# A change to a kernel

A Trainium2 kernel in raw Bass. Each change is traced through the code before it is run; then its result is given, and at the end why.

## The inputs

From the reference program:

~~~python
D_MODEL = 1024
BATCH = 1
SEQ = 512
DEPTH = 1
DEC_BATCH = 1
DEC_SEQ = 32
PAST_LEN = 128
CHUNK = 64
CONV_WIDTH = 31
D_CONV = D_MODEL
D_GMLP = D_MODEL
GMLP_CHUNK = 128
GMLP_GROUPS = 8
GMLP_GROUP_DIM = D_GMLP // GMLP_GROUPS
N_GROUPS = 4
EXPERTS_PER_GROUP = 8
N_EXPERTS = N_GROUPS * EXPERTS_PER_GROUP
TOP_K = 2
D_EXPERT = D_MODEL // 4
D_IN = 2 * D_CONV + 2 * D_GMLP + 2 * D_MODEL
EPS = 1e-6
kernel_name = "hybrid_conv_gmlp_hmoe_stream_step"
_drawn_inputs = setup_inputs
def setup_inputs(seed: int = 0) -> dict:
    key = jax.random.key(seed)
    ks = jax.random.split(key, 40)
    f32 = jnp.float32
    nrm = lambda k, shape, s: jax.random.normal(k, shape, f32) * s
    L = DEPTH
    return {
        "x_prompt": nrm(ks[0], (BATCH, SEQ, D_MODEL), 1.0),
        "x_sample": nrm(ks[1], (DEC_BATCH, DEC_SEQ, D_MODEL), 1.0),
        "cache_conv": nrm(ks[2], (L, DEC_BATCH, CONV_WIDTH - 1, D_CONV), 1.0),
        "c_prompt": nrm(ks[3], (BATCH, D_MODEL), 1.0),
        "c_sample": nrm(ks[4], (DEC_BATCH, D_MODEL), 1.0),
        "w_ada": nrm(ks[5], (L, D_MODEL, 6 * D_MODEL), 0.5 * D_MODEL ** -0.5),
        "b_ada": nrm(ks[6], (L, 6 * D_MODEL), 0.02),
        "g_norm1": 1.0 + nrm(ks[7], (L, D_MODEL), 0.02),
        "g_norm2": 1.0 + nrm(ks[8], (L, D_MODEL), 0.02),
        "w_in": nrm(ks[9], (L, D_MODEL, D_IN), D_MODEL ** -0.5),
        "b_in": nrm(ks[10], (L, D_IN), 0.02),
        "conv_w": nrm(ks[11], (L, CONV_WIDTH, D_CONV), CONV_WIDTH ** -0.5),
        "conv_b": nrm(ks[12], (L, D_CONV), 0.02),
        "ln_g": 1.0 + nrm(ks[13], (L, D_CONV), 0.02),
        "ln_b": nrm(ks[14], (L, D_CONV), 0.02),
        "w_a": nrm(ks[15], (L, D_CONV, D_MODEL), D_CONV ** -0.5),
        "v_ln_g": 1.0 + nrm(ks[16], (L, D_GMLP), 0.02),
        "v_ln_b": nrm(ks[17], (L, D_GMLP), 0.02),
        "w_s": nrm(ks[18], (L, GMLP_GROUPS, GMLP_CHUNK, GMLP_CHUNK), GMLP_CHUNK ** -0.5),
        "b_s": 1.0 + nrm(ks[19], (L, GMLP_GROUPS, GMLP_CHUNK), 0.1),
        "w_b": nrm(ks[20], (L, D_GMLP, D_MODEL), D_GMLP ** -0.5),
        "w_o": nrm(ks[21], (L, D_MODEL, D_MODEL), D_MODEL ** -0.5),
        "w_rg": nrm(ks[22], (L, D_MODEL, N_GROUPS), D_MODEL ** -0.5),
        "b_rg": nrm(ks[23], (L, N_GROUPS), 0.01),
        "w_re": nrm(ks[24], (L, D_MODEL, N_EXPERTS), D_MODEL ** -0.5),
        "b_re": nrm(ks[25], (L, N_EXPERTS), 0.01),
        "w_gate": nrm(ks[26], (L, N_EXPERTS, D_MODEL, D_EXPERT), D_MODEL ** -0.5),
        "w_up": nrm(ks[27], (L, N_EXPERTS, D_MODEL, D_EXPERT), D_MODEL ** -0.5),
        "w_down": nrm(ks[28], (L, N_EXPERTS, D_EXPERT, D_MODEL), D_EXPERT ** -0.5),
        "g_final": 1.0 + nrm(ks[29], (D_MODEL,), 0.02),
        "w_ada_f": nrm(ks[30], (D_MODEL, 2 * D_MODEL), 0.5 * D_MODEL ** -0.5),
        "b_ada_f": nrm(ks[31], (2 * D_MODEL,), 0.02),
    }
def setup_inputs(seed=0):
    import zlib
    import numpy as np
    out = dict(_drawn_inputs(seed))
    spreads = {}
    factors = {'g_norm2': 5.136,
     'b_in': 2.748,
     'conv_b': 8.0,
     'ln_g': 8.0,
     'ln_b': 8.0,
     'v_ln_g': 2.842,
     'v_ln_b': 2.873,
     'b_s': 4.05,
     'b_rg': 8.0,
     'b_re': 8.0,
     'g_final': 8.306,
     'b_ada_f': 2.812}
    for name, (base, spread) in spreads.items():
        noise = np.random.default_rng([zlib.crc32(name.encode()), seed]).standard_normal(out[name].shape)
        drawn = base * np.exp(spread * noise) if base else spread * noise
        out[name] = __import__('jax').numpy.asarray(drawn.astype(out[name].dtype))
    for name, factor in factors.items():
        out[name] = (out[name] * factor).astype(out[name].dtype)
    return out
~~~

## The kernel

This version passes the check below. Parts that the changes do not touch are left out, as marked.

~~~python
from contextlib import ExitStack
import numpy as np
import concourse.bass as bass
from concourse import mybir
F32 = mybir.dt.float32
F32R = mybir.dt.float32r
I32 = mybir.dt.int32
BF16 = mybir.dt.bfloat16
U32 = mybir.dt.uint32
ALU = mybir.AluOpType
ACT = mybir.ActivationFunctionType
AX = mybir.AxisListType.X
ds = bass.ds
P = 128
D = 1024
KT = D // P
NPROMPT, NSAMPLE = 512, 32
T = NPROMPT + NSAMPLE
TT = 5
# ... lines 20 to 26 left out
SAMPLE0 = NPROMPT + HIST
EPS = 1e-6
NG, EPG, NE = 4, 8, 32
DE = 256
# ... lines 31 to 40 stand in the diff
NMOD = 8 * D
O_X, O_H, O_A, O_C, O_S, O_U, O_V, O_W = 0, 5120, 9472, 14304, 18896, 23248, 27600, 32720
O_T = 34048
ARENA = 40912
H2_BANK = [6, 2, 4, 6, 2]
ADA1_BANK = [0, 1, 4, 5]
def build(nc, a, y_out, hist_p_out, hist_s_out, v_out):
    with ExitStack() as ctx:
        def sb(name, shape, dt=F32):
            return ctx.enter_context(nc.sbuf_tensor(name, shape, dt))
        def sem(name):
            return ctx.enter_context(nc.semaphore(name))
        PS = ctx.enter_context(nc.psum_tensor("PS", [P, 8, 512], F32))
        def split_parts(name, at, *dims):
# ... lines 55 to 57 left out
            with ExitStack() as place:
                if at:
                    place.enter_context(nc.sbuf_tensor(f"{name}_before", [P, at], F32))
# ... lines 61 to 67 left out
        def halves_of(at, n):
            with ExitStack() as place:
                place.enter_context(nc.sbuf_tensor("b3_before", [P, at], F32))
                return place.enter_context(nc.sbuf_tensor("b3", [P, n], BF16))[:, :]
# ... lines 72 to 95 left out
        before = view(O_U + 2560, P)
# ... lines 97 to 102 left out
        WG = [[view(O_A + 12288 * s + 6144 * h, KT, DE) for h in range(2)] for s in range(2)]
        WU = [[view(O_A + 12288 * s + 6144 * h + 2048, KT, DE) for h in range(2)] for s in range(2)]
        WD = [[view(O_A + 12288 * s + 6144 * h + 4096, 2, D) for h in range(2)] for s in range(2)]
# ... lines 106 to 111 left out
        hG = view(O_H + 2048, 2, KT * SLOTS)
# ... lines 113 to 115 left out
        heT = view(O_T + 2048 + 2 * DE, 2, SLOTS)
# ... lines 117 to 120 left out
        def table(*dims):
            n = 1
            for d in dims:
                n *= d
            r = view(at_w[0], *dims)
            at_w[0] += n
            return r
        ident = sb("ident", [P, P])
# ... lines 129 to 156 left out
        vsd = sb("vsd", [P, 8])
        bn = sb("bn", [P, 2, 6])
        mv = sb("mv", [P, TT, 2])
        wr = sb("wr", [P, KT, NLOG])
        brb = sb("brb", [P, NLOG])
        tokI = sb("tokI", [SLOTS, TILES], U32)
# ... lines 163 to 169 stand in the diff
        mod = nc.dram_tensor("mod", (2, NMOD), F32, kind="Internal").ap()
        h2d = nc.dram_tensor("h2d", (T, D), F32, kind="Internal").ap()
        pairs = nc.dram_tensor("pairs", (2 * T, D), F32, kind="Internal").ap()
        consts = sem("consts")
# ... lines 174 to 189 left out
        loads_begun, turns_begun, gathers_begun, scatters_begun = (sem(n) for n in ("loads_begun", "turns_begun", "gathers_begun", "scatters_begun"))
# ... lines 191 to 197 left out
        dve_step = sem("dve_step")
# ... lines 199 to 206 left out
        merged, mix_added, gated, v_var, v_sd = (sem(n) for n in ("merged", "mix_added", "gated", "v_var", "v_sd"))
        o_ps, o_drained = sem("o_ps"), sem("o_drained")
        mb_in, mb2_in = sem("mb_in"), sem("mb2_in")
        x1_ready, x1_sd, h2_ready, h2_ps, h2_copied = (sem(n) for n in ("x1_ready", "x1_sd", "h2_ready", "h2_ps", "h2_copied"))
# ... lines 211 to 218 stand in the diff
        t_ps, hg_ready, gu_done, sil_ready, he_ready, he_ps, het_ready, down_done = (sem(n) for n in ("t_ps", "hg_ready", "gu_done", "sil_ready", "he_ready", "he_ps", "het_ready", "down_done"))
        experts_done = sem("experts_done")
        g2_in, g2_scaled, g2_ready, y_dve = sem("g2_in"), sem("g2_scaled"), sem("g2_ready"), sem("y_dve")
        f_paired = sem("f_paired")
# ... lines 223 to 226 left out
        iota = sb("iota", [P, SLOTS])
        tokidI = sb("tokidI", [P, TT], I32)
        tokid = sb("tokid", [P, TT])
# ... lines 230 to 242 left out
        rank = table(2, TT)
        cmp = table(NE, STEPS)
        cum = table(2, 2 * NE)
        outside = table(2, TT)
        ovs = table(2, TT)
        eid = table(2, TT)
        q8 = table(2 * TT, STEPS)
        rev = table(1, EPG)
        q = table(2, TT)
        tile = table(2, TT)
        off = table(2, TT)
        TOH = table(2 * TT, UNITS)
# ... lines 255 to 262 stand in the diff
        def cnt(i, c, per=1, more=0):
            return c * per + more if i is None else i * per + (c * per + more)
        def col(i, c):
            return slice(c, c + 1) if i is None else ds(i + c, 1)
        def slot(t):
            return (t + 1) % 2
        def tiles(eng, first, last, step, peeled=0):
            peeled += (last + 1 - first - peeled) % 2
            for t in range(first, first + peeled):
                step(None, t, slot(t))
            first += peeled
            if first <= last:
                with eng.Fori(0, (last + 1 - first) // 2) as half:
                    i = half * 2
# ... lines 277 to 284 stand in the diff
        Q_A, Q_U = 4, 12
        NGATE = 2 * KT
        NB = 12
        V_ORDER = [(0, 0), (1, 0), None, (2, 0), (3, 0), (0, 1), (1, 1), (2, 1), (3, 1)]
# ... lines 289 to 295 left out
        w_gate = a["w_gate"][0].rearrange("e (p k) n -> e p (k n)", p=P)
        w_up = a["w_up"][0].rearrange("e (p k) n -> e p (k n)", p=P)
        w_down = a["w_down"][0].rearrange("e (k p) n -> e p k n", p=P)
        b_adaf = a["b_ada_f"].rearrange("(o n) -> o n", o=1)
        @block.sync
        def _(sp):
# ... lines 302 to 334 left out
            for s, rows in ((0, P), (1, NSAMPLE)):
                g_rows = P if s == 0 else 2 * NSAMPLE
                sp.dma_start(g1b[s][0:g_rows, :], mod_vec(2, g_rows, s)).then_inc(mb_in, 16)
                sp.dma_start(a2b[s][0:rows, :], mod_vec(4, rows, s)).then_inc(mb_in, 16)
            sp.wait_ge(mod_added, NB)
            sp.dma_start(gn2b, a["g_norm2"].to_broadcast([P, D])).then_inc(mb2_in, 16)
            sp.wait_ge(dve_drained, KT + NGATE)
# ... lines 342 to 383 stand in the diff
                    sp.dma_start(dst[s][0:rows, :], mod_vec(n, rows, s)).then_inc(fin_in, 16)
            with some_overflow(sp):
                tiles(sp, ALWAYS + 1, TILES, over)
# ... lines 387 to 397 left out
        def _(pe):
# ... lines 399 to 408 left out
            pe.transpose(PS[:, 0, 0:16], c16[:, :], ident[0:16, 0:16]).then_inc(start_ps, 1)
# ... lines 410 to 438 left out
            pe.transpose(PS[:, 0, 256:344], VR[0:88, 2, :], ident[0:88, 0:88]).then_inc(start_ps, 1)
# ... lines 440 to 477 left out
            for g, (what, bank) in enumerate(zip(V_ORDER, V_BANK)):
# ... lines 479 to 487 left out
                else:
                    t, hf = what
# ... lines 490 to 636 left out
            for t in range(TT):
                for s in range(t + 1):
                    pe.matmul(PS[:, 1, t * NE:(t + 1) * NE], beforeB[:, :] if s == t else onesB[:, :], OHs[:, s, :],
                              start=(s == 0), stop=(s == t))
# ... lines 641 to 646 stand in the diff
                    last = pe.matmul(PS[h * CAP:(h + 1) * CAP, 2, 0:3 * TILES], FOH[:, n, :], R[:, n, h * 3 * TILES:(h + 1) * 3 * TILES],
                                     start=(n == 0), stop=(n == 2 * TT - 1))
            last.then_inc(tab_ps, 1)
            def turn_rows(i, t, b):
                pe.wait_ge(gathered[b], cnt(i, t, 8, 8 * (1 - b)))
                pe.sem_inc(turns_begun)
                if t >= 2:
                    pe.wait_ge(hg_ready, cnt(i, t, 2, -2))
                    pe.sem_inc(turns_begun)
# ... lines 656 to 669 stand in the diff
                pe.wait_ge(he_ready, cnt(i, t))
                pe.sem_inc(turns_begun)
                for k in range(2):
# ... lines 673 to 685 stand in the diff
                turn_rows(i, t + 1, 1 - b)
                down(i, t - 1, 1 - b)
                turn_hidden(i, t)
            def expert_tiles(first, last):
                turn_rows(None, first, slot(first))
# ... lines 691 to 697 stand in the diff
                down(None, last, slot(last))
            pe.wait_ge(routed, 1)
            expert_tiles(1, ALWAYS)
            with some_overflow(pe):
                expert_tiles(ALWAYS + 1, TILES)
# ... lines 703 to 713 left out
        def _(act):
# ... lines 715 to 721 left out
            def rows(name):
                return a[name].rearrange("o (j p) -> (o j) p", p=P)
            act.dma_start(VR[TAPS * KT - P:P, 1, :], rows("conv_b")).then_inc(vec_in, 16)
            act.dma_start(VR[0:48, 2, :], rows("b_in")).then_inc(vec_in, 16)
            act.dma_start(VR[48:56, 2, :], rows("ln_g")).then_inc(vec_in, 16)
            act.dma_start(VR[56:64, 2, :], rows("ln_b")).then_inc(vec_in, 16)
            act.dma_start(VR[64:72, 2, :], rows("g_norm1")).then_inc(vec_in, 16)
# ... lines 729 to 744 left out
            act.sem_inc(act_drained, Q_A)
# ... lines 746 to 761 left out
            act.dma_start(brb[:, NG:NLOG], a["b_re"].to_broadcast([P, NE])).then_inc(rt_in, 16)
            act.wait_ge(start_dr, 3)
            act.wait_ge(aF_written, 4)
            for n in range(KT):
                b = 4 * (n % 2)
                act.wait_ge(w_used, U_A + n + 1)
                for bank, c0, w, at in ((b, 0, H, HIST), (b + 1, 0, NPROMPT - H, HIST + H), (b + 1, NPROMPT - H, NSAMPLE, 2 * HIST + NPROMPT)):
                    act.activation(aF[:, n, at:at + w], PS[:, bank, c0:c0 + w], ACT.Identity, bias=VT[:, COL_BIN + n:COL_BIN + n + 1]).then_inc(glu_ready, 1)
# ... lines 770 to 783 left out
            for g, (what, bank) in enumerate(zip(V_ORDER, V_BANK)):
# ... lines 785 to 788 left out
                for hf in (0, 1) if g == 2 else (what[1],):
                    src = PS[NSAMPLE * hf:NSAMPLE * (hf + 1), bank + hf, :] if g == 2 else PS[:, bank, :]
                    t = 4 if g == 2 else what[0]
                    act.activation(v[0:WIDTH[t], t, hf * 512:(hf + 1) * 512], src, ACT.Gelu_apprx_tanh).then_inc(v_gelu, 1)
# ... lines 793 to 870 left out
            def take_rows(i, t, b):
                act.wait_ge(t_ps, cnt(i, t))
                act.activation(hG[:, b, 0:512], PS[:, 0, :], ACT.Copy).then_inc(hg_ready, 1)
            def swish_gate(i, t):
                act.wait_ge(gu_done, cnt(i, t))
                act.activation(sil, PS[:, 2, 0:DE], ACT.Silu).then_inc(sil_ready, 1)
            def scale_g2(i, t, b):
# ... lines 878 to 917 stand in the diff
        def _(dve):
            steps_done = [0]
            def then(ins):
                steps_done[0] += 1
                ins.then_inc(dve_step, 1)
                dve.wait_ge(dve_step, steps_done[0])
            def soon(ins):
                steps_done[0] += 1
                ins.then_inc(dve_step, 1)
# ... lines 927 to 939 left out
            def normalise_x(t):
# ... lines 941 to 943 left out
                dve.tensor_scalar(xn[0:w, t % 2, :], x[0:w, t, :], rs[0:w, t:t + 1], None, ALU.mult).then_inc(xn_ready, 1)
# ... lines 945 to 968 left out
            for s in range(2):
                ins = dve.scalar_tensor_tensor(out=S1[:, s, :], in0=VT[:, COL_MOD + 2 * KT + s:COL_MOD + 4 * KT:2], scalar=1.0,
# ... lines 971 to 976 left out
            for j in range(0, KT, 2):
                for s, (c0, c1) in enumerate(((0, NPROMPT), (NPROMPT, T))):
                    dve.tensor_scalar(hT[:, j, c0:c1], hT[:, j, c0:c1], S1[:, s, j:j + 1],
                                      VT[:, COL_MOD + 2 * j + s:COL_MOD + 2 * j + s + 1], ALU.mult, ALU.add).then_inc(h_even, 1)
# ... lines 981 to 989 left out
            def tile_of(buf, j, c0, n):
                return buf[:, ds(j, 1), c0:c0 + n].rearrange("p o t -> p (o t)")
            with dve.Fori(0, KT // 2) as half:
# ... lines 993 to 995 left out
                for b in range(2):
                    for at, w, first in ((HIST, NPROMPT, 0), (2 * HIST + NPROMPT, NSAMPLE, NPROMPT)):
                        dve.tensor_tensor(tile_of(aF, i + b, at, w), tile_of(aF, i + b, at, w), tile_of(cv, i + b, first, w),
                                          ALU.mult).then_inc(aF_written, 1)
                dve.wait_ge(aF_written, i * 2 + 8)
                for k in range(TAPS):
                    for b in range(2):
                        total, src = tile_of(cv, i + b, 0, CONV), tile_of(aF, i + b, k, CONV)
                        tap = VT[:, ds(i + (k * KT + b), 1)]
                        if k == 0:
                            dve.tensor_scalar(total, src, tap, VT[:, ds(i + (COL_CB + b), 1)], ALU.mult, ALU.add).then_inc(conv_step, 1)
                        else:
                            dve.wait_ge(conv_step, i * TAPS + (2 * (k - 1) + b + 1))
                            dve.scalar_tensor_tensor(out=total, in0=src, scalar=tap, in1=total, op0=ALU.mult, op1=ALU.add).then_inc(conv_step, 1)
            def add_tiles(src):
                dve.wait_ge(dve_step, steps_done[0])
                for j in range(1, KT):
                    ins = dve.tensor_tensor(rstdc[:, :], src[:, 0, :] if j == 1 else rstdc[:, :], src[:, j, :], ALU.add)
# ... lines 1014 to 1019 left out
            for j in range(KT):
                dve.tensor_tensor(gL[:, j, :], hT[:, j, :], gH[:, j, :], ALU.subtract).then_inc(g_split, 1)
# ... lines 1022 to 1044 left out
            for j in range(KT):
                dve.tensor_tensor(two(cv[:, j, :]), two(cv[:, j, :]), PS[:, 6:8, 0:CH], ALU.subtract).then_inc(centred, 1)
            dve.wait_ge(act_drained, Q_U + 4)
            dve.wait_ge(hist_stored, 32)
            for h in range(KT):
# ... lines 1050 to 1059 left out
                dve.tensor_tensor(uT[:, h, :], uT[:, h, :], tmp[:, b, 0:T], ALU.mult).then_inc(gated, 1)
# ... lines 1061 to 1065 left out
            for j in range(KT):
                dve.tensor_tensor(cv[:, j, :], cv[:, j, :], rstdc[:, :], ALU.mult).then_inc(c_normed, 1)
            def merge(j):
# ... lines 1069 to 1075 left out
                if j < KT:
                    dve.tensor_tensor(m_j, y, two(gB[:, j, :]), ALU.mult).then_inc(dve_drained, 1)
                else:
                    if j >= KT + 2:
                        dve.wait_ge(merged, j - KT - 1)
                    dve.tensor_tensor(two(tmp[:, 2 + b, 0:T]), y, two(gA[:, j - KT, :]), ALU.mult).then_inc(dve_drained, 1)
# ... lines 1082 to 1102 left out
            for t in range(TT):
                w, s = WIDTH[t], t // 4
                for hf in range(2):
                    if t < 4:
                        dve.wait_ge(o_ps, (1, 3, 2, 4)[2 * t + hf] if t < 2 else 2 * t + hf + 1)
                    else:
                        dve.wait_ge(w_used, U_O + 2)
                    cols, r0 = slice(hf * 512, (hf + 1) * 512), NSAMPLE if (t, hf) == (4, 1) else 0
                    dve.tensor_tensor(mg[0:w, cols], PS[r0:r0 + w, (2 * t + hf) % 8, :], g1b[s][r0:r0 + w, cols], ALU.mult).then_inc(o_drained, 1)
# ... lines 1112 to 1122 left out
            def wide(ap, *shape):
                return ap.to_broadcast(list(shape))
            def first_one(out, logits, n, best):
                then(dve.tensor_reduce(best, logits, AX, ALU.max))
                then(dve.tensor_tensor(scr[:, :, 0:n], logits, wide(best.unsqueeze(2), P, TT, n), ALU.is_equal))
                then(dve.tensor_tensor(scr[:, :, 0:n], scr[:, :, 0:n], wide(rev[:, 0:1, EPG - n:EPG], P, TT, n), ALU.mult))
                then(dve.tensor_reduce(mx[:, 3, :], scr[:, :, 0:n], AX, ALU.max))
                then(dve.tensor_tensor(out, scr[:, :, 0:n], wide(mx[:, 3, :].unsqueeze(2), P, TT, n), ALU.is_equal))
            soon(dve.tensor_scalar(rev[:, 0, :], iota[:, 0:EPG], -1.0, float(EPG), ALU.mult, ALU.add))
            for k in range(2):
                soon(dve.tensor_copy(vals[:, 0, k, :], tokid[:, :]))
# ... lines 1134 to 1139 stand in the diff
                                   wide(brb[:, :].unsqueeze(1), P, 4, NLOG), ALU.add))
            then(dve.tensor_tensor(lg[0:NSAMPLE, 4, :], PS[0:NSAMPLE, 4, 4 * NLOG:5 * NLOG], brb[0:NSAMPLE, :], ALU.add))
            groups = lg[:, :, 0:NG]
            first_one(one_g, groups, NG, mx[:, 0, :])
            soon(dve.tensor_tensor(diffs[:, :, 0:NG], groups, wide(mx[:, 0, :].unsqueeze(2), P, TT, NG), ALU.subtract))
# ... lines 1145 to 1154 left out
            dve.tensor_tensor(diffs[:, :, NG], mx[:, 2, :], mx[:, 1, :], ALU.subtract).then_inc(log_ready, 1)
            then(dve.tensor_tensor(one_g, one_g, wide(valid[:, :].unsqueeze(2), P, TT, NG), ALU.mult))
            for g in range(NG):
                for k in range(2):
                    ins = dve.tensor_tensor(OH[:, k, :, g * EPG:(g + 1) * EPG], one_e[:, k], wide(one_g[:, :, g:g + 1], P, TT, EPG), ALU.mult)
                    (then if (g, k) == (NG - 1, 1) else soon)(ins)
# ... lines 1161 to 1171 stand in the diff
            then(dve.reciprocal(vals[:, 2, 0, :], mx[:, 0, :]))
            soon(dve.tensor_tensor(vals[:, 2, 1, :], vals[:, 2, 0, :], exps[:, :, NG], ALU.mult))
            dve.wait_ge(rank_ps, 1)
            earlier = PS[:, 1, 0:TT * NE].rearrange("p (t e) -> p t e", e=NE)
            for k in range(2):
# ... lines 1177 to 1198 stand in the diff
            for n in range(3):
                what = vals[:, n].rearrange("p k t -> p (k t)")
                for h in range(2):
                    at = (3 * h + n) * TILES
                    last = dve.tensor_tensor(R[:, :, at:at + TILES], TOH[:, :, h::2], wide(what.unsqueeze(2), P, 2 * TT, TILES), ALU.mult)
# ... lines 1204 to 1213 stand in the diff
            then(dve.tensor_copy(wsel[:, 0, :], PS[0:SLOTS, 2, 2 * TILES:3 * TILES]))
            then(dve.scalar_tensor_tensor(out=wsel[:, 1, :], in0=PS[0:SLOTS, 2, 0:TILES], scalar=float(NPROMPT), in1=wsel[:, 0, :],
                                          op0=ALU.is_ge, op1=ALU.mult))
            soon(dve.tensor_tensor(wsel[:, 0, :], wsel[:, 0, :], wsel[:, 1, :], ALU.subtract))
# ... lines 1218 to 1224 stand in the diff
            def gate_hidden(i, t):
                dve.wait_ge(sil_ready, cnt(i, t))
                dve.tensor_tensor(he, PS[:, 2, DE:2 * DE], sil, ALU.mult).then_inc(he_ready, 1)
            def take_hidden(i, t):
                dve.wait_ge(he_ps, cnt(i, t))
                dve.tensor_copy(heT.rearrange("p k s -> p (k s)"), PS[:, 3, 0:2 * SLOTS]).then_inc(het_ready, 1)
            def select_g2(i, t, b):
                dve.wait_ge(g2_scaled, cnt(i, t))
                dve.scalar_tensor_tensor(out=gsel[b], in0=g2b[1], scalar=wsel[:, 1, col(i, t - 1)], in1=gsel[b],
                                         op0=ALU.mult, op1=ALU.add).then_inc(g2_ready, 1)
            def weigh(i, t, b):
                dve.wait_ge(g2_ready, cnt(i, t))
                dve.wait_ge(down_done, cnt(i, t))
                if t >= 3:
                    dve.wait_ge(scattered[b], cnt(i, t, 8, -8 * (1 + b)))
                dve.tensor_tensor(Y[:, b, :], PS[:, 4 + 2 * b:6 + 2 * b, :].rearrange("p h n -> p (h n)"), gsel[b], ALU.mult).then_inc(y_dve, 1)
            def expert_tile(i, t, b):
# ... lines 1242 to 1246 left out
            def expert_tiles(first, last, peeled):
                take_rows(None, first, slot(first))
                gate_hidden(None, first)
                take_rows(None, first + 1, slot(first + 1))
                take_hidden(None, first)
                select_g2(None, first, slot(first))
                tiles(dve, first + 1, last - 1, expert_tile, peeled)
                gate_hidden(None, last)
                weigh(None, last - 1, slot(last - 1))
# ... lines 1256 to 1262 stand in the diff
            for s, rows in ((0, P), (1, NSAMPLE)):
                then(dve.scalar_tensor_tensor(out=afb[s][0:rows, :], in0=afb[s][0:rows, :], scalar=1.0, in1=gfb[0:rows, :],
                                              op0=ALU.add, op1=ALU.mult))
            def finish(t):
# ... lines 1267 to 1282 left out
        def _(pool):
            pool.memset(cT32[:, :, :], 0.0).then_inc(consts, 1)
            pool.memset(ident[:, :], 0.0).then_inc(consts, 1)
# ... lines 1286 to 1294 left out
            pool.iota(iotaI[:, :], pattern=[[1, SLOTS]], base=0, channel_multiplier=0).then_inc(consts, 1)
            pool.iota(tokidI[:, :], pattern=[[P, TT]], base=0, channel_multiplier=1).then_inc(consts, 1)
# ... lines 1297 to 1301 left out
            for m in range(STEPS):
                pool.memset(steps[:, m:m + 1], float(CAP * (m + 1))).then_inc(consts, 1)
# ... lines 1304 to 1308 left out
            def low_gate(q):
                for m in range(2):
                    pool.wait_ge(gw_high, 2 * q + m + 1)
                    pool.tensor_tensor(wL2[q % 2][:, m], WP[q % 2][:, m], wH2[q % 2][:, m], ALU.subtract).then_inc(gw_split, 1)
# ... lines 1313 to 1315 left out
            for t in (3, 4):
                vt = v[0:WIDTH[t], t, :]
                pool.wait_ge(v_scaled, t - 2)
                pool.tensor_tensor(vt, vt, vgb[0:WIDTH[t], :], ALU.mult).then_inc(v_gained, 1)
# ... lines 1320 to 1327 left out
            for j in range(KT):
                pool.wait_ge(centred, j + 1)
                pool.tensor_tensor(sq[:, j, :], cv[:, j, :], cv[:, j, :], ALU.mult).then_inc(squared, 1)
# ... lines 1331 to 1359 left out
            def gather(i, t, b):
                if t >= 3:
                    pool.wait_ge(t_ps, cnt(i, t, 1, -2))
                pool.tensor_copy(gidx[b][:, :], tokI[:, col(i, t - 1)]).then_inc(g_idx, 1)
                pool.wait_ge(g_idx, cnt(i, t))
                pool.sem_inc(gathers_begun)
# ... lines 1366 to 1368 left out
            def scatter(i, t, b):
                if t >= 3:
                    pool.wait_ge(scattered[b], cnt(i, t, 8, -8 * (1 + b)))
                pool.tensor_copy(sidx[b][:, :], pairI[:, col(i, t - 1)]).then_inc(s_idx, 1)
                pool.wait_ge(s_idx, cnt(i, t))
                pool.wait_ge(y_dve, cnt(i, t))
                pool.sem_inc(scatters_begun)
# ... lines 1376 to 1378 left out
            def rows_in_and_out(i, t, b):
                gather(i, t + 3, 1 - b)
                scatter(i, t, b)
# ... lines 1382 to 1388 stand in the diff
                    pool.wait_ge(scattered[b], 16 * ((last + 1 - b) // 2))
            expert_tiles(1, ALWAYS)
            with some_overflow(pool):
                expert_tiles(ALWAYS + 1, TILES)
            pool.sem_inc(experts_done)
# ... lines 1394 to 1411 left out
~~~

## The check

Each version is built for the chip and then run in the instruction-level simulator with its race detector on. The run must end, and the outputs must be finite and agree with the reference within bounds. A version can fail by a data race, a semaphore race, a deadlock, NaN or inf, wrong values, a read of memory that it has not written, or a refusal by the build. The simulator fills memory that was never written with NaN and refuses most reads of bytes that still belong to an earlier tile. The race detector takes semaphore waits and drains, with what follows from them, as order. Queue order serves between TensorE's matmuls and transposes, except in the row-tile case below; on another engine it does not order a compute instruction's write after an earlier compute instruction's read, whatever the distance. It also counts as data races, when nothing orders them, two engines on one PSUM bank and 32-partition quadrant, reads included; two matmuls from different row tiles of one tiling mode into one bank and quadrant; and two Pool instructions in which different Q7 cores both read or both write the same 16 partitions, the cores being counted from each operand's start partition. A wait on an engine's compute instruction covers its earlier compute instructions. Most reads of SBUF or PSUM bytes last written under another tensor's name are refused, padding included.

## Change 1, to the kernel above

~~~diff
--- before.py
+++ after.py
@@ -31,10 +31,13 @@
 SLOTS = 128
 CAP = SLOTS // 2
 OVER = 18
-UNITS = NE + OVER
-OWN = NE // 2
+NSTATIC, NWIDE = 4, 6
+NDYN = NE - NSTATIC
+NPAIR = (NDYN - NWIDE) // 2
+OWN = NSTATIC // 2 + NWIDE + NPAIR
+UNITS = 2 * OWN + OVER
 TILES = UNITS // 2
-ALWAYS = OWN + 3
+ALWAYS = OWN + 1
 STEPS = T // CAP
 NLOG = NG + NE
 BLK = 512
@@ -163,7 +166,7 @@
         pairI = sb("pairI", [SLOTS, TILES], U32)
         wsel = sb("wsel", [SLOTS, 2, TILES])
         gsel = [mg, wsT[:, :, :].rearrange("p h t -> p (h t)")]
-        over_expert = sb("over_expert", [1, OVER + 1], I32)
+        owner = sb("owner", [1, UNITS + 1], I32)
         gidx = [sb(f"gidx{b}", [SLOTS, 1], U32) for b in range(2)]
         sidx = [sb(f"sidx{b}", [SLOTS, 1], U32) for b in range(2)]
         COL_CB, COL_BIN, COL_LG, COL_LB, COL_G1, COL_BA, COL_MOD = 248, 256, 304, 312, 320, 328, 344
@@ -211,8 +214,9 @@
         h2_stored = [sem("h2_stored0"), sem("h2_stored1")]
         log_ps, log_ready, e_ready, oh_ready, rank_ps, tab_ready, tab_ps = (sem(n) for n in ("log_ps", "log_ready", "e_ready", "oh_ready", "rank_ps", "tab_ready", "tab_ps"))
         routed = sem("routed")
-        gu_full = [sem("gu_full0"), sem("gu_full1")]
-        wd_full = [sem("wd_full0"), sem("wd_full1")]
+        own_tab, own_ps, owned = sem("own_tab"), sem("own_ps"), sem("owned")
+        gu_full = [sem(f"gu_full{r}") for r in range(4)]
+        wd_full = [sem(f"wd_full{r}") for r in range(4)]
         g_idx, s_idx = sem("g_idx"), sem("s_idx")
         gathered = [sem("gathered0"), sem("gathered1")]
         scattered = [sem("scattered0"), sem("scattered1")]
@@ -255,8 +259,14 @@
         FOH = table(2 * TT, CAP)
         R = table(2 * TT, 2 * 3 * TILES)
         un = table(TILES)
-        ocmp = table(OVER, NE)
-        oex = table(OVER)
+        key = table(1, NDYN)
+        higher = table(NDYN, NDYN)
+        place = table(8, NDYN)
+        base = table(3, NE)
+        owned_by = table(2, NE)
+        revn = table(1, NE)
+        own_col = table(2)
+        is_wide = table(2, TT)
         assert at_w[0] <= ARENA
         NCONST = 14 + STEPS
         block = ctx.enter_context(nc.Block())
@@ -277,8 +287,22 @@
                     for m in range(2):
                         step(i, first + m, slot(first + m))
         def some_overflow(eng):
-            n = eng.value_load(over_expert[0:1, OVER:OVER + 1], min_val=0, max_val=OVER)
+            eng.wait_ge(owned, 1)
+            n = eng.value_load(owner[0:1, UNITS:UNITS + 1], min_val=0, max_val=OVER)
             return eng.If(n > 2 * (ALWAYS - OWN))
+        in_tile = [[]]
+        for t in range(1, ALWAYS + 1):
+            first = in_tile[-1][-1] + 1 if t > 1 else 0
+            alone = 2 < t <= 2 + 2 * NWIDE and t % 2 == 1
+            in_tile.append([first] if alone else [first, first + 1])
+        tile_of = {n: t for t, ns in enumerate(in_tile) for n in ns}
+        LOADS = len(tile_of)
+        def unit_of(n):
+            return 2 * (tile_of[n] - 1) + in_tile[tile_of[n]].index(n)
+        def uses(n):
+            return n // 4 + 1
+        def later(t):
+            return 2 if t % 2 == 1 else 0, -3 if t % 2 == 1 else -2
         def full(eng, n):
             eng.wait_ge(w_full[n % 2], 32 * (n // 2 - 1))
         U_A, U_V, U_U, U_G, U_YB, U_YA, U_O = 4, 12, 14, 18, 26, 28, 30
@@ -342,42 +366,38 @@
             for s, rows in ((0, P), (1, NSAMPLE)):
                 sp.dma_start(sh2b[s][0:rows, :], mod_vec(3, rows, s)).then_inc(mb2_in, 16)
             sp.wait_ge(hist_ps, 2)
-            def load_gu(i, t, b, expert):
-                if t >= 3:
-                    sp.wait_ge(gu_done, cnt(i, t, 1, -2))
-                    sp.sem_inc(loads_begun)
-                for h in range(2):
-                    e = expert(i, t, h)
-                    sp.dma_start(WG[b][h].rearrange("p k n -> p (k n)"), w_gate[e].rearrange("o p n -> (o p) n")).then_inc(gu_full[b], 16)
-                    sp.dma_start(WU[b][h].rearrange("p k n -> p (k n)"), w_up[e].rearrange("o p n -> (o p) n")).then_inc(gu_full[b], 16)
-            def load_d(t, b, expert):
-                for h in range(2):
-                    sp.dma_start(WD[b][h], w_down[expert(None, t, h)].rearrange("o p k n -> (o p) k n")).then_inc(wd_full[b], 16)
-            def fixed(i, t, h):
-                return slice(2 * (t - 1) + h, 2 * (t - 1) + h + 1) if i is None else ds(i * 2 + (2 * (t - 1) + h), 1)
-            def owner(i, t, h):
-                at = 2 * (t - 1 - OWN) + h
-                at = slice(at, at + 1) if i is None else ds(i * 2 + at, 1)
-                e = sp.value_load(over_expert[0:1, at], min_val=0, max_val=NE - 1)
-                return ds(e, 1)
-            load_gu(None, 1, 0, fixed)
-            load_d(1, 0, fixed)
+            def load_gu(r, e):
+                b, h = r // 2, r % 2
+                sp.dma_start(WG[b][h].rearrange("p k n -> p (k n)"), w_gate[e].rearrange("o p n -> (o p) n")).then_inc(gu_full[r], 16)
+                sp.dma_start(WU[b][h].rearrange("p k n -> p (k n)"), w_up[e].rearrange("o p n -> (o p) n")).then_inc(gu_full[r], 16)
+            def load_first(n):
+                load_gu(n, slice(n, n + 1))
+                sp.dma_start(WD[n // 2][n % 2], w_down[n:n + 1].rearrange("o p k n -> (o p) k n")).then_inc(wd_full[n], 16)
+            load_first(0)
+            load_first(1)
             sp.wait_ge(h2_ready, TT)
             sp.wait_ge(w_used, U_O + 2)
-            load_gu(None, 2, 1, fixed)
-            load_d(2, 1, fixed)
-            def own(i, t, b):
-                load_gu(i, t, b, fixed)
+            load_first(2)
+            load_first(3)
+            def load_owned(at, r):
+                at = slice(at, at + 1) if isinstance(at, int) else ds(at, 1)
+                e = sp.value_load(owner[0:1, at], min_val=0, max_val=NE - 1)
+                load_gu(r, ds(e, 1))
             def over(i, t, b):
-                load_gu(i, t, b, owner)
+                sp.wait_ge(gu_done, cnt(i, t, 1, -2))
+                sp.sem_inc(loads_begun)
+                for h in range(2):
+                    at = 2 * (t - 1) + h
+                    load_owned(at if i is None else i * 2 + at, later(t)[0] + h)
             sp.wait_ge(routed, 1)
             for p in range(2):
                 sp.wait_ge(mod_stored[p], 16 * 6)
             for s in range(2):
                 sp.dma_start(g2b[s], mod_vec(5, P, s)).then_inc(g2_in, 16)
-            tiles(sp, 3, OWN, own)
-            for t in range(OWN + 1, ALWAYS + 1):
-                over(None, t, slot(t))
+            sp.wait_ge(owned, 1)
+            for n in range(4, LOADS):
+                sp.wait_ge(gu_done, tile_of[n - 4])
+                load_owned(unit_of(n), n % 4)
             sp.dma_start(gfb, a["g_final"].rearrange("(o n) -> o n", o=1).to_broadcast([P, D])).then_inc(fin_in, 16)
             for s, rows in ((0, P), (1, NSAMPLE)):
                 for n, dst in ((6, shfb), (7, afb)):
@@ -641,6 +661,8 @@
             for s in range(TT):
                 last = pe.matmul(PS[:, 1, TT * NE:(TT + 1) * NE], onesB[:, :], OHs[:, s, :], start=(s == 0), stop=(s == TT - 1))
             last.then_inc(rank_ps, 1)
+            pe.wait_ge(own_tab, 1)
+            pe.matmul(PS[0:1, 3, 0:P], own_col[:, 0:1], ident[:, :], start=True, stop=True).then_inc(own_ps, 1)
             pe.wait_ge(tab_ready, 1)
             for n in range(2 * TT):
                 for h in range(2):
@@ -656,14 +678,24 @@
                 for k in range(KT):
                     last = pe.transpose(PS[:, k // 4, (k % 4) * SLOTS:(k % 4 + 1) * SLOTS], G[:, b, k::KT], ident[:, :])
                 last.then_inc(t_ps, 1)
+            def weights(i, t, full_of, per):
+                if t <= ALWAYS:
+                    for n in in_tile[t]:
+                        pe.wait_ge(full_of[n % 4], per * uses(n))
+                    return [n % 4 for n in in_tile[t]]
+                r0, more = later(t)
+                for h in range(2):
+                    pe.wait_ge(full_of[r0 + h], cnt(i, t, per // 2, per // 2 * more))
+                return [r0, r0 + 1]
             def gate_up(i, t, b):
-                pe.wait_ge(gu_full[b], cnt(i, t, 32, 32 * (1 - b)))
+                slots = weights(i, t, gu_full, 32)
                 pe.wait_ge(hg_ready, cnt(i, t, 2))
-                for n, w in enumerate((WG[b], WU[b])):
+                rows = SLOTS // len(slots)
+                for n, buf in enumerate((WG, WU)):
                     for k in range(KT):
-                        for h in range(2):
-                            last = pe.matmul(PS[h * CAP:(h + 1) * CAP, 2, n * DE:(n + 1) * DE],
-                                             hG[:, b, k * SLOTS + h * CAP:k * SLOTS + (h + 1) * CAP], w[h][:, k, :],
+                        for h, r in enumerate(slots):
+                            last = pe.matmul(PS[h * rows:(h + 1) * rows, 2, n * DE:(n + 1) * DE],
+                                             hG[:, b, k * SLOTS + h * rows:k * SLOTS + (h + 1) * rows], buf[r // 2][r % 2][:, k, :],
                                              start=(k == 0), stop=(k == KT - 1))
                 last.then_inc(gu_done, 1)
             def turn_hidden(i, t):
@@ -673,13 +705,14 @@
                     last = pe.transpose(PS[:, 3, k * SLOTS:(k + 1) * SLOTS], he[:, k * P:(k + 1) * P], ident[:, :])
                 last.then_inc(he_ps, 1)
             def down(i, t, b):
-                pe.wait_ge(wd_full[b], cnt(i, t, 16, 16 * (1 - b)))
+                slots = weights(i, t, wd_full, 16)
                 pe.wait_ge(het_ready, cnt(i, t))
+                rows = SLOTS // len(slots)
                 for hf in range(2):
                     for k in range(2):
-                        for h in range(2):
-                            last = pe.matmul(PS[h * CAP:(h + 1) * CAP, 4 + 2 * b + hf, :], heT[:, k, h * CAP:(h + 1) * CAP],
-                                             WD[b][h][:, k, hf * 512:(hf + 1) * 512], start=(k == 0), stop=(k == 1))
+                        for h, r in enumerate(slots):
+                            last = pe.matmul(PS[h * rows:(h + 1) * rows, 4 + 2 * b + hf, :], heT[:, k, h * rows:(h + 1) * rows],
+                                             WD[r // 2][r % 2][:, k, hf * 512:(hf + 1) * 512], start=(k == 0), stop=(k == 1))
                 last.then_inc(down_done, 1)
             def expert_tile(i, t, b):
                 gate_up(i, t, b)
@@ -691,7 +724,7 @@
                 gate_up(None, first, slot(first))
                 turn_rows(None, first + 1, slot(first + 1))
                 turn_hidden(None, first)
-                tiles(pe, first + 1, last - 1, expert_tile)
+                tiles(pe, first + 1, last - 1, expert_tile, ALWAYS - 2 if first == 1 else 0)
                 gate_up(None, last, slot(last))
                 down(None, last - 1, slot(last - 1))
                 turn_hidden(None, last)
@@ -878,40 +911,43 @@
                 if t >= 3:
                     act.wait_ge(y_dve, cnt(i, t, 1, -2))
                 act.activation(gsel[b], g2b[0], ACT.Copy, scale=wsel[:, 0, col(i, t - 1)]).then_inc(g2_scaled, 1)
-            def load_d(i, t, b):
+            def load_d(at, r):
+                at = slice(at, at + 1) if isinstance(at, int) else ds(at, 1)
+                e = act.value_load(owner[0:1, at], min_val=0, max_val=NE - 1)
+                act.dma_start(WD[r // 2][r % 2], w_down[ds(e, 1)].rearrange("o p k n -> (o p) k n")).then_inc(wd_full[r], 16)
+            def load_later(i, t):
                 for h in range(2):
                     at = 2 * (t - 1) + h
-                    if at < NE:
-                        e = slice(at, at + 1) if i is None else ds(i * 2 + at, 1)
-                    else:
-                        at -= NE
-                        at = slice(at, at + 1) if i is None else ds(i * 2 + at, 1)
-                        e = ds(act.value_load(over_expert[0:1, at], min_val=0, max_val=NE - 1), 1)
-                    act.dma_start(WD[b][h], w_down[e].rearrange("o p k n -> (o p) k n")).then_inc(wd_full[b], 16)
+                    load_d(at if i is None else i * 2 + at, later(t)[0] + h)
             def expert_tile(i, t, b):
                 swish_gate(i, t)
                 take_rows(i, t + 1, 1 - b)
                 scale_g2(i, t, b)
                 act.wait_ge(down_done, cnt(i, t, 1, -1))
-                load_d(i, t + 1, 1 - b)
-            def expert_tiles(first, last, groups):
+                if t < ALWAYS:
+                    for n in range(4, LOADS):
+                        if tile_of[n - 4] == t - 1:
+                            load_d(unit_of(n), n % 4)
+                else:
+                    load_later(i, t + 1)
+            def expert_tiles(first, last, peeled):
                 take_rows(None, first, slot(first))
                 swish_gate(None, first)
                 take_rows(None, first + 1, slot(first + 1))
                 scale_g2(None, first, slot(first))
-                at = first + 1
-                for end, peeled in groups:
-                    tiles(act, at, end, expert_tile, peeled)
-                    at = end + 1
+                tiles(act, first + 1, last - 1, expert_tile, peeled)
                 swish_gate(None, last)
                 scale_g2(None, last, slot(last))
             act.wait_ge(routed, 1)
+            act.wait_ge(owned, 1)
             act.wait_ge(g2_in, 32)
-            expert_tiles(1, ALWAYS, ((OWN - 1, 2), (ALWAYS - 1, 2)))
+            expert_tiles(1, ALWAYS, ALWAYS - 2)
+            act.wait_ge(down_done, ALWAYS - 1)
             with some_overflow(act):
-                load_d(None, ALWAYS + 1, slot(ALWAYS + 1))
-                load_d(None, ALWAYS + 2, slot(ALWAYS + 2))
-                expert_tiles(ALWAYS + 1, TILES, ((TILES - 1, 0),))
+                act.wait_ge(down_done, ALWAYS)
+                load_later(None, ALWAYS + 1)
+                load_later(None, ALWAYS + 2)
+                expert_tiles(ALWAYS + 1, TILES, 0)
             for t in range(TT):
                 deviation(t, TT, f_sum, f_sd, sqj)
         @block.vector
@@ -1134,6 +1170,10 @@
                 soon(dve.tensor_scalar(vals[:, 1, k, :], tokid[:, :], 1.0, float(k * T + 1), ALU.mult, ALU.add))
                 soon(dve.tensor_scalar(outside[:, k, :], valid[:, :], -float(UNITS), float(UNITS), ALU.mult, ALU.add))
             soon(dve.memset(cum, 0.0))
+            soon(dve.tensor_scalar(revn[:, 0, :], iota[:, 0:NE], -1.0, float(NE - 1), ALU.mult, ALU.add))
+            soon(dve.tensor_copy(base[:, 0, :], iota[:, 0:NE]))
+            soon(dve.memset(base[:, 1, :], 0.0))
+            soon(dve.tensor_scalar(own_col[:, 1:2], tokid[:, 0:1], -2.0 * OWN, None, ALU.add))
             then(dve.memset(lg, 0.0))
             dve.wait_ge(log_ps, 1)
             soon(dve.tensor_tensor(lg[:, 0:4, :], PS[:, 4, 0:4 * NLOG].rearrange("p (t n) -> p t n", n=NLOG),
@@ -1161,11 +1201,10 @@
             dve.tensor_tensor(OHs[:, :, :], OH[:, 0], OH[:, 1], ALU.add).then_inc(oh_ready, 1)
             pair_oh = OH.rearrange("p k t e -> p (k t) e")
             flat = {n: ap.rearrange("p a b -> p (a b)") for n, ap in
-                    (("rank", rank), ("ovs", ovs), ("eid", eid), ("q", q), ("tile", tile), ("off", off), ("outside", outside))}
+                    (("rank", rank), ("ovs", ovs), ("eid", eid), ("q", q), ("tile", tile), ("off", off), ("outside", outside), ("is_wide", is_wide))}
             def dot(out, with_e):
                 then(dve.tensor_tensor(prod, pair_oh, wide(with_e.unsqueeze(1), P, 2 * TT, NE), ALU.mult))
                 then(dve.tensor_reduce(out, prod, AX, ALU.add))
-            dot(flat["eid"], iota[:, 0:NE])
             dve.wait_ge(e_ready, 1)
             then(dve.tensor_reduce(mx[:, 0, :], exps[:, :, 0:NG], AX, ALU.add))
             then(dve.scalar_tensor_tensor(out=mx[:, 0, :], in0=exps[:, :, NG], scalar=1.0, in1=mx[:, 0, :], op0=ALU.add, op1=ALU.mult))
@@ -1177,22 +1216,47 @@
                 soon(dve.tensor_tensor(prod[:, k * TT:(k + 1) * TT, :], OH[:, k], earlier, ALU.mult))
             then(dve.tensor_tensor(cmp, wide(PS[:, 1, TT * NE:(TT + 1) * NE].unsqueeze(2), P, NE, STEPS),
                                    wide(steps[:, :].unsqueeze(1), P, NE, STEPS), ALU.is_gt))
+            soon(dve.scalar_tensor_tensor(out=key[:, 0, :], in0=PS[:, 1, TT * NE + NSTATIC:(TT + 1) * NE], scalar=float(NE), in1=revn[:, 0, NSTATIC:NE],
+                                          op0=ALU.mult, op1=ALU.add))
             soon(dve.tensor_reduce(cum[:, 0, NE:2 * NE], cmp, AX, ALU.add))
             then(dve.tensor_reduce(flat["rank"], prod, AX, ALU.add))
+            then(dve.tensor_tensor(higher, wide(key[:, 0:1, :], P, NDYN, NDYN), wide(key[:, 0, :].unsqueeze(2), P, NDYN, NDYN), ALU.is_gt))
+            rnk, right, alone, j, low, both, add = (place[:, n, :] for n in range(7))
+            then(dve.tensor_reduce(rnk, higher, AX, ALU.add))
+            soon(dve.tensor_scalar(right, rnk, float(NWIDE + NPAIR), None, ALU.is_ge))
+            then(dve.tensor_scalar(alone, rnk, float(NWIDE), None, ALU.is_lt))
+            soon(dve.tensor_copy(base[:, 1, NSTATIC:NE], alone))
+            soon(dve.scalar_tensor_tensor(out=add, in0=alone, scalar=float(4 * NWIDE - 2 + 64), in1=right, op0=ALU.mult, op1=ALU.add))
+            then(dve.scalar_tensor_tensor(out=j, in0=right, scalar=-float(NPAIR), in1=rnk, op0=ALU.mult, op1=ALU.add))
+            then(dve.tensor_scalar(low, j, 4.0, -float(4 * NWIDE - 2), ALU.mult, ALU.add))
+            soon(dve.tensor_tensor(cum[:, 0, NE:2 * NE], cum[:, 0, NE:2 * NE], base[:, 1, :], ALU.subtract))
+            then(dve.tensor_scalar(both, j, 2.0, 4.0, ALU.mult, ALU.add))
+            soon(dve.tensor_scalar(cum[:, 0, NE:2 * NE], cum[:, 0, NE:2 * NE], 0.0, None, ALU.max))
+            then(dve.tensor_tensor(both, both, low, ALU.min))
+            then(dve.tensor_tensor(base[:, 0, NSTATIC:NE], both, add, ALU.add))
+            dot(flat["eid"], base[:, 0, :])
             at, step = 0, 1
             while step < NE:
                 then(dve.tensor_tensor(cum[:, 1 - at, NE:2 * NE], cum[:, at, NE:2 * NE], cum[:, at, NE - step:2 * NE - step], ALU.add))
                 at, step = 1 - at, 2 * step
             upto, before_it = cum[:, at, NE:2 * NE], cum[:, at, NE - 1:2 * NE - 1]
-            dot(flat["ovs"], before_it)
+            soon(dve.scalar_tensor_tensor(out=owned_by[:, 0, :], in0=base[:, 1, :], scalar=-64.0, in1=base[:, 0, :], op0=ALU.mult, op1=ALU.add))
+            then(dve.scalar_tensor_tensor(out=base[:, 2, :], in0=before_it, scalar=2.0 * OWN - 1.0, in1=base[:, 1, :], op0=ALU.add, op1=ALU.subtract))
+            then(dve.scalar_tensor_tensor(out=owned_by[:, 0, :], in0=owned_by[:, 0, :], scalar=tokid[:, 0:1], in1=iota[:, 0:NE], op0=ALU.is_equal, op1=ALU.mult))
+            then(dve.scalar_tensor_tensor(out=owned_by[:, 1, :], in0=upto, scalar=own_col[:, 1:2], in1=owned_by[:, 0, :], op0=ALU.is_le, op1=ALU.add))
+            soon(dve.tensor_reduce(own_col[:, 0:1], owned_by[:, 1, :], AX, ALU.add))
+            dot(flat["ovs"], base[:, 2, :])
+            dve.sem_inc(own_tab)
+            soon(dve.tensor_scalar(flat["is_wide"], flat["eid"], 64.0, None, ALU.is_ge))
             then(dve.tensor_tensor(q8, wide(flat["rank"].unsqueeze(2), P, 2 * TT, STEPS), wide(steps[:, :].unsqueeze(1), P, 2 * TT, STEPS), ALU.is_ge))
+            soon(dve.scalar_tensor_tensor(out=flat["eid"], in0=flat["is_wide"], scalar=-64.0, in1=flat["eid"], op0=ALU.mult, op1=ALU.add))
             then(dve.tensor_reduce(flat["q"], q8, AX, ALU.add))
             soon(dve.scalar_tensor_tensor(out=flat["off"], in0=flat["q"], scalar=-float(CAP), in1=flat["rank"], op0=ALU.mult, op1=ALU.add))
-            then(dve.tensor_tensor(flat["ovs"], flat["ovs"], flat["q"], ALU.add))
-            soon(dve.scalar_tensor_tensor(out=flat["ovs"], in0=flat["ovs"], scalar=float(NE - 1), in1=flat["eid"], op0=ALU.add, op1=ALU.subtract))
-            then(dve.tensor_scalar(flat["q"], flat["q"], 1.0, None, ALU.min))
+            soon(dve.tensor_tensor(flat["ovs"], flat["ovs"], flat["eid"], ALU.subtract))
+            then(dve.tensor_tensor(flat["is_wide"], flat["q"], flat["is_wide"], ALU.is_gt))
             soon(dve.tensor_tensor(flat["eid"], flat["eid"], flat["outside"], ALU.add))
-            then(dve.tensor_tensor(flat["ovs"], flat["ovs"], flat["q"], ALU.mult))
+            then(dve.tensor_tensor(flat["ovs"], flat["ovs"], flat["is_wide"], ALU.mult))
+            then(dve.tensor_tensor(flat["eid"], flat["eid"], flat["q"], ALU.add))
             then(dve.tensor_tensor(flat["tile"], flat["eid"], flat["ovs"], ALU.add))
             soon(dve.tensor_tensor(FOH, wide(flat["off"].unsqueeze(2), P, 2 * TT, CAP), wide(iota[:, 0:CAP].unsqueeze(1), P, 2 * TT, CAP), ALU.is_equal))
             then(dve.tensor_tensor(TOH, wide(flat["tile"].unsqueeze(2), P, 2 * TT, UNITS), wide(iota[:, 0:UNITS].unsqueeze(1), P, 2 * TT, UNITS), ALU.is_equal))
@@ -1204,10 +1268,7 @@
                     if (n, h) < (2, 1):
                         soon(last)
             last.then_inc(tab_ready, 1)
-            then(dve.tensor_tensor(ocmp, wide(upto.unsqueeze(1), P, OVER, NE), wide(iota[:, 0:OVER].unsqueeze(2), P, OVER, NE), ALU.is_le))
-            then(dve.tensor_reduce(oex, ocmp, AX, ALU.add))
-            soon(dve.tensor_scalar(over_expert[0:1, 0:OVER], oex[0:1, :], float(NE - 1), None, ALU.min))
-            then(dve.tensor_copy(over_expert[0:1, OVER:OVER + 1], upto[0:1, NE - 1:NE]))
+            soon(dve.tensor_copy(owner[0:1, UNITS:UNITS + 1], upto[0:1, NE - 1:NE]))
             dve.wait_ge(tab_ps, 1)
             then(dve.tensor_scalar(un[0:SLOTS, :], PS[0:SLOTS, 2, TILES:2 * TILES], 0.0, 4096.0, ALU.is_equal, ALU.mult))
             soon(dve.tensor_tensor(tokI[:, :], PS[0:SLOTS, 2, 0:TILES], un[0:SLOTS, :], ALU.add))
@@ -1218,7 +1279,9 @@
             dve.scalar_tensor_tensor(out=pairI[:, :], in0=PS[0:SLOTS, 2, TILES:2 * TILES], scalar=-1.0, in1=un[0:SLOTS, :],
                                      op0=ALU.add, op1=ALU.add).then_inc(routed, 1)
             dve.wait_ge(routed, 1)
-            dve.wait_ge(dve_step, steps_done[0])
+            dve.wait_ge(own_ps, 1)
+            then(dve.tensor_scalar(owner[0:1, 0:UNITS], PS[0:1, 3, 0:UNITS], float(NE - 1), None, ALU.min))
+            dve.sem_inc(owned)
             def take_rows(i, t, b):
                 dve.wait_ge(t_ps, cnt(i, t))
                 dve.tensor_copy(hG[:, b, 512:1024], PS[:, 1, :]).then_inc(hg_ready, 1)
@@ -1256,7 +1319,7 @@
                 take_hidden(None, last)
                 select_g2(None, last, slot(last))
                 weigh(None, last, slot(last))
-            expert_tiles(1, ALWAYS, 2)
+            expert_tiles(1, ALWAYS, ALWAYS - 2)
             with some_overflow(dve):
                 expert_tiles(ALWAYS + 1, TILES, 0)
             dve.wait_ge(fin_in, 16 * 5)
@@ -1382,7 +1445,7 @@
             def expert_tiles(first, last):
                 for t in range(first, first + 3):
                     gather(None, t, slot(t))
-                tiles(pool, first, last - 3, rows_in_and_out, 3)
+                tiles(pool, first, last - 3, rows_in_and_out, ALWAYS - 3 if first == 1 else 0)
                 for t in range(last - 2, last + 1):
                     scatter(None, t, slot(t))
                 for b in range(2):
~~~

### Trace

1. Hunks in order.
   - Constants: NSTATIC=4, NWIDE=6, NDYN=28, NPAIR=11, OWN=2+6+11=19, UNITS=56, TILES=28, ALWAYS=20.
   - `owner` [1,57] replaces `over_expert`.
   - Semaphores: `own_tab`, `own_ps`, `owned`, four `gu_full`, four `wd_full`.
   - Tables: `key`, `higher`, `place`, `base`, `owned_by`, `revn`, `own_col`, `is_wide`.
   - Helpers: `in_tile`, `tile_of`, `unit_of`, `later`; `some_overflow` waits `owned`.
   - SP: gate and up loads by ring slot.
   - PE: `own_col` matmul into bank 3, `weights`, whole-row tiles in `gate_up` and `down`, more peeling.
   - ACT: `load_d`, `load_later`, peeling.
   - DVE: sorting of experts, unit numbers, `owner`, slot arithmetic.
   - Pool: peeling.

2. The static schedule. `alone = 2 < t <= 14 and t % 2 == 1` makes tiles 3, 5, 7, 9, 11, 13 single. The lists are 1:[0,1], 2:[2,3], 3:[4], 4:[5,6], 5:[7], 6:[8,9], ..., 14:[20,21], 15:[22,23], ..., 19:[30,31], 20:[32,33]. LOADS=34. `unit_of(4)=2*(3-1)=4` and `unit_of(7)=8`. Units 4,8,...,24 must therefore belong to the six wide experts. Pairs own units 6,10,...,26 in tiles 4 to 14, then 28,30,...,36 in tiles 15 to 19.

3. Does a load overwrite weights in use? SP waits `gu_done` for `tile_of[n - 4]`: n=4 waits 1, n=6 waits 2, n=33 waits 18. ACT at tile t waits `down_done` t-1 and loads each n with `tile_of[n - 4] == t - 1`: t=2 gives 4 and 5, t=19 gives 32 and 33. The prior reader has completed in each case.

4. Do the full counts agree at the hand-over? Tile 20 uses slots 0 and 1, the ninth use, gate/up count 288. Tile 21 uses slots 2 and 3, also their ninth: `16*21-48=288`, down `8*21-24=144`. Tile 22 uses slots 0 and 1 for the tenth time: `16*22-32=320`. ACT waits `down_done` 20 before loading 21 and 22, and SP waits `gu_done` 19 before 21. The counts close.

5. Peeling. PE, ACT and DVE run tiles 2 to 19 with 18 peeled, so `i` is None whenever `in_tile` is indexed. Pool runs 1 to 17 with 17 peeled. The overflow loops begin on 21 or 22 with an even count, so parity holds. The final scatter waits for last=20 are 160 and 160, ten tiles each. No cycle appears: `down(4)` at PE tile 5 needs load 6, which ACT issues after `down_done` 2.

6. The bank 3 matmul. `own_col[:, 0:1]` by `ident` gives [1,128], fp32 in one bank. `dve.sem_inc(own_tab)` follows the waits inside `dot`, and these cover the earlier `soon(dve.tensor_reduce(own_col[:, 0:1], ...))`. DVE reads bank 3 after `own_ps`, and its `then` completes before `owned`. The next printed bank 3 writer is `turn_hidden(1)`, behind `he_ready`, which DVE produces later. This handshake also delivers `owner[UNITS]` before any `value_load`. Does PE stall on `own_tab` before `tab_ready`? DVE gives `own_tab` first, so it does not.

7. Ownership arithmetic. `own_col[:,1]` is p-38. For p<38 `upto <= p-38` is false, leaving the sum of experts whose unit equals p. For p>=38 it counts finished experts. That form is right if every unit has one owner.

8. The unit numbers now, with rank k. `right = k >= 17`, `alone = k < 6`, `j = k - 11*right`. `low` is `j*4 - float(4 * NWIDE - 2)`, which is 4j-22. `both` is 2j+4, then the minimum with `low`. `add` is 86 for a wide expert and 1 for a right-hand one.
   - k=0: j=0, low=-22, both=4, minimum -22, plus 86 gives 64. Less the wide mark of 64, this is unit 0. Step 2 requires unit 4.
   - k=5: low=-2, plus 86 gives 84, unit 20. Unit 24 is required.
   - k=6: j=6, low=2, both=16, giving unit 2; k=17 gives unit 3. Units 6 and 7 are required.
   - k=11: low=22, where 26 is required.
   - k=12: minimum of 28 and 26 is 26, where 28 is required.
   - k=13: minimum of 30 and 30 is 30, correct; so is k=16, at 36.

9. Does a later line shift these back? `then(dve.tensor_tensor(base[:, 0, NSTATIC:NE], both, add, ALU.add))` stores them directly. `dot(flat["eid"], base[:, 0, :])` uses them for routing, subtracting only 64 for wide experts. `base[:, 0, 0:4]` stays iota, so static experts 0 to 3 keep units 0 to 3. Nothing moves the dynamic ones up by four.

10. Consequence. The busiest dynamic expert shares unit 0, and unit 1 for its ranks 64 to 127, with static experts 0 and 1; k=6 and k=17 share units 2 and 3 with experts 2 and 3. In `R` and `FOH`, two token-choices then have the same tile and offset. The PE matmul over all pairs adds their token ids, their pair numbers plus one, and their weights. For pairs 10 and 20 the sum 11+21 less 1 gives `pairI` 31, so neither row 10 nor row 20 is the intended destination. A larger sum can exceed the table's 1088 rows; the sentinel 4096 implies that out-of-range indices are dropped, though the DMA's bound lines are left out.

11. What is met afterwards. Each of the 544 tokens has two rows of `pairs`, and a scatter is the writer meant for each row. Collided rows are not written by their own unit; an accidental sum can hit only some of them. `pairs` is Internal DRAM and no printed line initialises it. The final combining lines are left out, but they must consume both rows per token. Never-written rows hold NaN, which the final stage would read. If rows were initialised in an unseen line, finite wrong values would remain. An accidental duplicate scatter destination could also appear as a race, but that depends on the drawn routing.

12. Ranking. The ring, counters and bank 3 handshake hold. The unit offset is wrong on every schedule, with occupied units colliding under ordinary routing. Missing `pairs` rows make NaN the likeliest first symptom, ahead of finite wrong values, a refused unwritten read, or a race on duplicate rows. The forecast is failure with NaN.

Verdict before the run: it produces NaN or inf (chance of passing: 3 in 100).

### Result

The version failed with a data race.

~~~text
RaceCondition: Single-core race (core 0)
WRITE(pairs) without proper synchronization with prior op WRITE(pairs) that updates scattered0 to 16, but this WRITE only waited on scattered0 >= 0. Both are SDMA packets (numbered per (queue, engine) ring, over the whole run, in the order their producers registered them): prior is packet #41 on SWDGE queue 0 (qPoolDynamic) engine 5; current is packet #43 on SWDGE queue 0 (qPoolDynamic) engine 1: different SDMA engines of one queue, and nothing but a waited semaphore orders packets across engines. Remedy: wait the earlier DMA's semaphore before issuing the later one, or keep every packet of on [cut]
Prior Instruction I-7762 :  PL DMACopy out=[dt.float32@pairs_set:[[1024, 1088], [1, 1024]]] in=[dt.float32@arena_set+34048:[[40912, 128], [1, 1024]], dt.uint32@sidx0_set:[[1, 128], [1, 1]], R[Pool_val_1087_7738]] queue=qPoolDynamic mode=Copy oob_is_err=False cce_op=AluOpType.bypass single_packet=False ant_dge_precooked=False  update:S[scattered0]+=16
Current Instruction I-7772 :  PL DMACopy out=[dt.float32@pairs_set:[[1024, 1088], [1, 1024]]] in=[dt.float32@arena_set+35072:[[40912, 128], [1, 1024]], dt.uint32@sidx1_set:[[1, 128], [1, 1]], R[Pool_val_1087_7738]] queue=qPoolDynamic mode=Copy oob_is_err=False cce_op=AluOpType.bypass single_packet=False ant_dge_precooked=False  update:S[scattered1]+=16
~~~

## Trying a fix

Steps 8 to 10 found the fault, and step 11 the symptom. `sidx0` and `sidx1` are the first two tiles' scatters, hence `scattered0 >= 0`; summed `pairI` rows overlap. `low` must be 4j-18, giving wide units 4 to 24 and pairs 6 to 36. The message is cut in its remedy.

~~~diff
--- before.py
+++ after.py
@@ -1229,5 +1229,5 @@
             soon(dve.scalar_tensor_tensor(out=add, in0=alone, scalar=float(4 * NWIDE - 2 + 64), in1=right, op0=ALU.mult, op1=ALU.add))
             then(dve.scalar_tensor_tensor(out=j, in0=right, scalar=-float(NPAIR), in1=rnk, op0=ALU.mult, op1=ALU.add))
-            then(dve.tensor_scalar(low, j, 4.0, -float(4 * NWIDE - 2), ALU.mult, ALU.add))
+            then(dve.tensor_scalar(low, j, 4.0, -float(4 * NWIDE - 6), ALU.mult, ALU.add))
             soon(dve.tensor_tensor(cum[:, 0, NE:2 * NE], cum[:, 0, NE:2 * NE], base[:, 1, :], ALU.subtract))
             then(dve.tensor_scalar(both, j, 2.0, 4.0, ALU.mult, ALU.add))
~~~

With 18 in place of 22, wide ranks give 4k+4, ranks 6 to 11 give 4j-18, and ranks 12 to 16 keep 2j+4, with right halves one higher. These match `unit_of`, so each pair row has one writer. No count or space changes. The remaining risk is a fault beyond the second tile, such as in the ring loads or overflow loops, which the early stop hid; their counts close on paper, so passing is likely. Chance of passing: 88 in 100.

The patched version passed the check.

The pass confirms that the duplicate rows between the scatters of tiles 1 and 2 came from the unit numbers. That a summed row was the repeated one is arithmetic; the message names no row. The patch cures the fault, adds no wait and gives up nothing of the change. No other printed place needs mending. The later ring loads passed only in this simulator run, and the pass does not show whether the drawn routing entered the overflow loops, which stand behind `some_overflow`. The patched version was not run on a chip.

## Why change 1 failed

The rule, as the message puts it: two DMAs that write one row on different SDMA engines need a waited semaphore between them. The Trainium skill's page on DMA says that nothing orders DMAs across the 16 engines.

`scatter` waits `scattered[b]` only for `t >= 3` and on its own parity, so neighbouring scatters may be in flight together. Before the change `flat["eid"]` came from `iota[:, 0:NE]`: each expert had its own unit, so their valid rows were disjoint and needed no order.

A chip would be harmed too: rows go astray whatever the order (not run).

The trace in hindsight. Steps 8 to 10 found the cause. Step 12 ranked its symptoms wrongly, with "Missing `pairs` rows make NaN the likeliest first symptom", and step 11 set the duplicate destination aside as something that "depends on the drawn routing".

That ranking never looked at how many chances there are or at when they arise. Tiles 1 and 2 hold up to 256 slots, many of them sums, in a table of 1088 rows, and both scatters run long before the final stage could read an unwritten row. Of the scatter waits, step 5 checked only Pool's final ones of 160. The lines `if t >= 3:` and `pool.wait_ge(scattered[b], ...)` leave neighbouring scatters unordered, so one repeated row suffices.

`owned_by` also sums the ids of the experts whose base unit is the same, so `owner` does not name the static expert at entries 0, 2 and 3, but no load reads its entries 0 to 3: `load_first` takes the weights of tiles 1 and 2 by fixed slices, and the later loads start at unit 4. The lost rows of step 11 share this cause, and the patched version removes it.

To carry over. When a change renumbers the units behind a scatter's index table, compute the unit of each rank and check that it is unique. If two collide, look first at which neighbouring scatters are in flight together, since a repeated row can be met before any missing row is read.
